# A change to a kernel

A Trainium2 kernel in raw Bass for eight cores. Each change is traced through the code before it is run; then its result is given, and at the end why.

## The inputs

From the reference program:

~~~python
D_MODEL = 1024
BATCH = 1
SEQ = 512
DEPTH = 2
N_EVEN = (DEPTH + 1) // 2
N_ODD = DEPTH // 2
D_FF = 2816
MIX_WIDTH = D_MODEL
ATTN_WIDTH = MIX_WIDTH // 2
DIFF_HEADS = 4
DIFF_HEAD_DIM = ATTN_WIDTH // (2 * DIFF_HEADS)
DIFF_V_DIM = 2 * DIFF_HEAD_DIM
POOL_WIDTH = MIX_WIDTH - ATTN_WIDTH
POOL_GROUPS = 4
POOL_GROUP_DIM = POOL_WIDTH // POOL_GROUPS
POOL_WINDOWS = (2, 4, 8, 16)
EVEN_IN = 3 * ATTN_WIDTH + POOL_WIDTH
CONV_WIDTH = 3
CONV_DIM = D_MODEL
Q_BLOCK = 128
EPS = 1e-6
kernel_name = "hybrid_diffattn_pool_shortconv_macaron"
_drawn_inputs = setup_inputs
def setup_inputs(seed: int = 0) -> dict:
    key = jax.random.key(seed)
    ks = iter(jax.random.split(key, 32))
    f32 = jnp.float32
    def nrm(shape, fan_in):
        return jax.random.normal(next(ks), shape, f32) * (fan_in ** -0.5)
    def gain(shape):
        return jnp.ones(shape, f32) + 0.05 * jax.random.normal(next(ks), shape, f32)
    return {
        "x": jax.random.normal(next(ks), (BATCH, SEQ, D_MODEL), f32),
        "ffn1_norm": gain((DEPTH, D_MODEL)),
        "ffn1_w_gate": nrm((DEPTH, D_MODEL, D_FF), D_MODEL),
        "ffn1_w_up": nrm((DEPTH, D_MODEL, D_FF), D_MODEL),
        "ffn1_w_down": nrm((DEPTH, D_FF, D_MODEL), D_FF),
        "ffn2_norm": gain((DEPTH, D_MODEL)),
        "ffn2_w_gate": nrm((DEPTH, D_MODEL, D_FF), D_MODEL),
        "ffn2_w_up": nrm((DEPTH, D_MODEL, D_FF), D_MODEL),
        "ffn2_w_down": nrm((DEPTH, D_FF, D_MODEL), D_FF),
        "mix_norm": gain((DEPTH, D_MODEL)),
        "even_w_in": nrm((N_EVEN, D_MODEL, EVEN_IN), D_MODEL),
        "even_w_out": nrm((N_EVEN, MIX_WIDTH, D_MODEL), MIX_WIDTH),
        "q_gain": gain((N_EVEN, DIFF_HEAD_DIM)),
        "k_gain": gain((N_EVEN, DIFF_HEAD_DIM)),
        "subln_gain": gain((N_EVEN, DIFF_V_DIM)),
        "lambda_q1": 0.1 * jax.random.normal(next(ks), (N_EVEN, DIFF_HEAD_DIM), f32),
        "lambda_k1": 0.1 * jax.random.normal(next(ks), (N_EVEN, DIFF_HEAD_DIM), f32),
        "lambda_q2": 0.1 * jax.random.normal(next(ks), (N_EVEN, DIFF_HEAD_DIM), f32),
        "lambda_k2": 0.1 * jax.random.normal(next(ks), (N_EVEN, DIFF_HEAD_DIM), f32),
        "w_pool": nrm((N_EVEN, POOL_GROUPS, POOL_GROUP_DIM, POOL_GROUP_DIM), POOL_GROUP_DIM),
        "pool_scale": gain((N_EVEN, POOL_WIDTH)),
        "odd_w_in": nrm((N_ODD, D_MODEL, 3 * CONV_DIM), D_MODEL),
        "conv_w": nrm((N_ODD, CONV_WIDTH, CONV_DIM), CONV_WIDTH),
        "odd_w_out": nrm((N_ODD, CONV_DIM, D_MODEL), CONV_DIM),
    }
def setup_inputs(seed=0):
    import zlib
    import numpy as np
    out = dict(_drawn_inputs(seed))
    spreads = {}
    factors = {'lambda_k2': 3.644}
    for name, (base, spread) in spreads.items():
        noise = np.random.default_rng([zlib.crc32(name.encode()), seed]).standard_normal(out[name].shape)
        drawn = base * np.exp(spread * noise) if base else spread * noise
        out[name] = __import__('jax').numpy.asarray(drawn.astype(out[name].dtype))
    for name, factor in factors.items():
        out[name] = (out[name] * factor).astype(out[name].dtype)
    return out
~~~

## The kernel

This version passes the check below. Parts that the changes do not touch are left out, as marked.

~~~python
from contextlib import ExitStack
import numpy as np
from concourse import mybir
F32 = mybir.dt.float32
F32R = mybir.dt.float32r
ALU = mybir.AluOpType
ACT = mybir.ActivationFunctionType
AX_X = mybir.AxisListType.X
CORES = 8
P = 128
D = 1024
T = 512
FF = 2816
NB = D // P
TB = T // P
FT = FF // P
GROUPS = (4, 3, 3, 3, 3, 3, 3)
HEADS = 4
HD = 64
# ... lines 20 to 25 left out
OWN = T // CORES
ROWS = OWN + CONV - 1
POOL_ROWS = ROWS + max(WINDOWS) - 1
UNIT = 8 * P
CHUNK = 512
HALVES = D // CHUNK
HALF_NB = NB // 2
CHUNKS = [(c, min(CHUNK, FF - c)) for c in range(0, FF, CHUNK)]
RAW = 20
GX_SLOTS = 8
X_SLOTS = 2
EXTRA = GX_SLOTS + X_SLOTS
SPLIT = 4
MORE_SPLIT = 3
LAG = 2
# ... lines 41 to 46 stand in the diff
U_K = FFN_UNITS
U_Q = U_K + 4
U_V = U_Q + 4
U_U = U_V + 4
U_EVEN_OUT = U_U + 4
U_FFN = [U_EVEN_OUT + 8, U_EVEN_OUT + 8 + FFN_UNITS]
U_ODD = U_FFN[1] + FFN_UNITS
U_ODD_OUT = U_ODD + 24
U_FFN.append(U_ODD_OUT + 8)
ODD_ORDER = (("c", 0), ("h", 0), ("c", 1), ("h", 1), ("b", 0), ("b", 1))
ODD_END = {which: U_ODD + 4 * (i + 1) for i, which in enumerate(ODD_ORDER)}
ODD_END["c", 0] += 2
UNITS = U_FFN[2] + FFN_UNITS
FFN_GU = 2 * NB * FF // UNIT
FFN_DOWN = FFN_UNITS - FFN_GU
FIRST_EXTRA = U_U + RAW
BEFORE_X = 10
FIRST_MORE = U_EVEN_OUT + 4
# ... lines 65 to 71 stand in the diff
COL_QGAIN = COL_PSCALE + HEADS
COL_KGAIN, COL_SUB, N_COLS = COL_QGAIN + 1, COL_QGAIN + 2, COL_QGAIN + 3
TURN_NORM = (2, 3, 4, 5)
FIRST_TILES = 2
FIRST_KS = ((0, 1), (2, 3), (4, 5), (6, 7))
WARM = 14
GATE_BANKS = (0, 2)
DOWN_BANKS = (4, 5, 6, 7)
SPREAD_BANK = 7
KV_BANK, Q_BANK, STAT_BANK, U_BANK = 0, 4, 5, 7
# ... lines 82 to 89 left out
PAIR_HEADS = 2
TURN_BANKS = (4, 5)
RES_BANKS = (6, 7)
# ... lines 93 to 99 left out
def down_order(tiles):
    early = range(len(DOWN_BANKS))
    return ([(m, k) for m in early for k in range(tiles - 1)] + [(m, tiles - 1) for m in early]
            + [(m, k) for m in range(len(DOWN_BANKS), NB) for k in range(tiles)])
def stream_plan():
# ... lines 105 to 107 left out
    def rows(name, layer, k, nk, col, width=CHUNK):
        units.append([(name, layer, k + j, col, width) for j in range(nk)])
    def chunk(name, layer, col, width=CHUNK, ks=(0, NB)):
        nk = UNIT // width
        for k in range(ks[0], ks[1], nk):
            rows(name, layer, k, nk, col, width)
    def ffn(which, layer):
        gate, up, down = (f"{which}_w_{kind}" for kind in ("gate", "up", "down"))
        for ks in ((0, HALF_NB), (HALF_NB, NB)):
            chunk(gate, layer, 0, CHUNK, ks)
            chunk(up, layer, 0, CHUNK, ks)
        for col, width in CHUNKS[1:]:
# ... lines 120 to 124 left out
        for ks in order:
            for n in range(HALVES):
                chunk(name, 0, n * CHUNK, CHUNK, ks)
    for q, n in enumerate(GROUPS):
# ... lines 129 to 136 left out
        tiles = [("ffn1_w_down", 0, first + k, m * P, P) for m, k in down_order(n)]
# ... lines 138 to 145 left out
    for which, half in ODD_ORDER:
# ... lines 147 to 156 left out
def raw_slots():
    slots, uses, before = [], [], []
    last, count = {}, {}
# ... lines 160 to 170 left out
        last[slot] = u
    return slots, uses, before
def split_slots():
    slots, before, counts, last = [], [], [], {}
    count, first = 0, None
    for u in range(UNITS):
# ... lines 177 to 179 left out
        else:
            if u < FIRST_MORE:
                slot = count % SPLIT
            else:
                first = count if first is None else first
                at = (count - first) % (SPLIT + MORE_SPLIT)
# ... lines 186 to 192 left out
def build(nc, x_in, stream, params, w_pool, lambdas, mask_in, windows_in, ident_in, pairs_in, halo_in, out):
    raw_slot, raw_use, slot_before = raw_slots()
    split_slot, split_before, split_count = split_slots()
    with ExitStack() as ctx:
        def sb(name, shape, dt=F32):
            return ctx.enter_context(nc.sbuf_tensor(name, shape, dt))
        def sem(name):
            return ctx.enter_context(nc.semaphore(name))
        with ExitStack() as later:
            def second_part(name, shape, dt=F32):
                return later.enter_context(nc.sbuf_tensor(name, shape, dt))
# ... lines 204 to 206 left out
        with ExitStack() as over_x:
            values = over_x.enter_context(nc.sbuf_tensor("values", [P, TB, T], F32))
            probs = over_x.enter_context(nc.sbuf_tensor("probs", [ROWS, 2, 2, T], F32))
        x = sb("x", [P, NB, T])
        with ExitStack() as over_h:
            def attention(name, shape):
                return over_h.enter_context(nc.sbuf_tensor(name, shape, F32))
# ... lines 214 to 220 left out
        with nc.sbuf_tensor("hs", [P, FT, 2, ROWS], F32R) as hs:
            pass
        with nc.sbuf_tensor("hs_pairs", [P, FT, 2, OWN], F32R) as hs_pairs:
            pass
        with nc.sbuf_tensor("kT", [P, HEADS, T], F32) as kT:
            pass
        R = sb("R", [P, T])
        acc = sb("acc", [P, T])
        gbuf = sb("gbuf", [P, T])
        ubuf = sb("ubuf", [P, T])
        squares = sb("squares", [P, 2, T])
        with nc.sbuf_tensor("gs_pairs", [P, NB, 2, OWN], F32R) as gs_pairs:
            pass
        with nc.sbuf_tensor("wT", [P, HEADS, TB, ROWS], F32) as wT:
            pass
# ... lines 236 to 241 stand in the diff
        with ExitStack() as over_tok:
            over_tok.enter_context(nc.sbuf_tensor("other_tok", [P, 3, CHUNK], F32))
            gx_own = over_tok.enter_context(nc.sbuf_tensor("gx_own", [P, NB, 2, POOL_ROWS], F32R))
        act_tok = sb("act_tok", [P, 2, CHUNK])
        hid_tok = sb("hid_tok", [P, 2, CHUNK])
        square_tok = sb("square_tok", [P, 2, CHUNK])
        u_tok = hid_tok[0:POOL_ROWS, 0, :]
        mask = act_tok[0:ROWS, 0, :]
        windows = act_tok[0:POOL_ROWS, 1, 0:HEADS * ROWS].rearrange("p (a n) -> p a n", n=ROWS)
        pairs = sb("pairs", [P, OWN])
        repeat = sb("repeat", [OWN, P])
# ... lines 253 to 270 left out
        zb = sb("zb", [P, HALVES, HALF_NB, ROWS])
        ps = ctx.enter_context(nc.psum_tensor("ps", [P, 8, T], F32))
# ... lines 273 to 294 left out
        (tok_new, tok_squared, tok_norm, xT_ps, g32_new, ghi_done, gs_ready, tok_silu,
         hid_new, hidT_ps, hs_hi, hs_ready, c_taken, z_new, b_taken, zT_ps, bT_ps, z_taken, conv_new, conv_hi,
         conv_ready, factor_ps, factor_ready, pair_gate, pair_up, pair_ps, pair_silu, pair_new, pair_hi,
         pair_ready, pair_low, step, pool_step) = (sem(n) for n in (
             "tok_new tok_squared tok_norm xT_ps g32_new ghi_done gs_ready tok_silu "
             "hid_new hidT_ps hs_hi hs_ready c_taken z_new b_taken zT_ps bT_ps z_taken conv_new conv_hi "
             "conv_ready factor_ps factor_ready pair_gate pair_up pair_ps pair_silu pair_new pair_hi "
             "pair_ready pair_low step pool_step").split())
        def raw_unit(u):
            slot = raw_slot[u]
            return raw[:, slot, :] if slot < RAW else raw_more[:, slot - RAW, :]
# ... lines 306 to 310 left out
        def splittable(u, used):
            return u < UNITS and (split_before[u] is None or split_before[u] < used)
# ... lines 313 to 315 left out
        def down_count(q, m):
            blocks = [(g, b) for g in range(q + 1) for b in range(NB) if g < q or b <= m]
            return sum(not down_last(g, b)[1] for g, b in blocks)
        def hidden_count(f, c):
            return len(CHUNKS) * f + c + 1
        def up_end(f, c):
            return U_FFN[f] + sum(2 * NB * width // UNIT for _, width in CHUNKS[:c + 1])
        def gate_end(f, c):
            return up_end(f, c) - (NB * CHUNKS[c][1] // UNIT if c else HALF_NB * CHUNK // UNIT)
        def turn_end(s, n):
# ... lines 326 to 331 stand in the diff
            return columns.unsqueeze(2).to_broadcast([P, columns.shape[1], width])
        block = ctx.enter_context(nc.Block())
        @block.sync
        def _(sp):
            def load(u):
                if slot_before[u] in WHOLE:
                    sp.wait_ge(w_used, slot_before[u] + 1)
                elif slot_before[u] is not None:
                    sp.wait_ge(lo_done, split_count[slot_before[u]])
# ... lines 341 to 344 left out
                sp.dma_start(raw_unit(u), stream[u]).then_inc(raw_in[raw_slot[u]], 16)
            def x_blocks(i):
                own = slice(X_BLOCKS[i], X_BLOCKS[i + 1])
                sp.dma_start(x[:, own, :], x_in[:, own, :]).then_inc(x_in_done[i], 16)
            sp.dma_start(raw_unit(0)[:, 0:CHUNK], stream[0, :, 0:CHUNK]).then_inc(first_half, 16)
            sp.dma_start(raw_unit(0)[:, CHUNK:], stream[0, :, CHUNK:]).then_inc(raw_in[raw_slot[0]], 16)
# ... lines 351 to 354 left out
            for dst, src in ((lam_rows[:, :, :], lambdas), (ident[:, :], ident_in), (mask, mask_in),
                             (windows, windows_in), (pool_w[:, :, :], w_pool), (halo[:, :], halo_in),
                             (pairs[:, :], pairs_in[:, 0:OWN]), (repeat[:, :], pairs_in[0:OWN, OWN:])):
                sp.dma_start(dst, src).then_inc(consts_in, 16)
            for u in range(4, UNITS):
                load(u)
            for n in range(HALVES):
                sp.wait_ge(tok_new, 2 * 4 + n + 1)
                sp.dma_start(out[:, n * CHUNK:(n + 1) * CHUNK],
                             x_tok[0:OWN, n * CHUNK:(n + 1) * CHUNK]).then_inc(stored, 16)
            sp.wait_ge(stored, 16 * HALVES)
        N_CONSTS = 8 * 16
        @block.gpsimd
        def _(pool):
# ... lines 369 to 371 left out
            for r in range(2):
# ... lines 373 to 377 left out
                for m in range(NB):
                    pool.wait_ge(sq_done, NB * r + m + 1)
                    pool.tensor_tensor(acc[:, :], acc[:, :], squares[:, m % 2, :],
                                       ALU.add).then_inc(sq_added, 1)
                    pool.wait_ge(sq_added, NB * r + m + 1)
            steps = [0]
            def then(instruction):
                steps[0] += 1
                instruction.then_inc(pool_step, 1)
                pool.wait_ge(pool_step, steps[0])
            def inverse_root(r, mean, total, count, power):
                then(pool.tensor_scalar(mean, total, 1.0 / count, EPS, ALU.mult, ALU.add))
# ... lines 390 to 392 left out
            for i in range(TB + 1):
                rows = P if i < TB else ROWS
                pool.wait_ge(qk_summed, i + 1)
                inverse_root(qk_rs[0:rows, i, :], qk_ms[0:rows, i, :], qk_ss[0:rows, i, :], HD,
                             minus_half[0:rows, :]).then_inc(qk_factors, 1)
            for i in range(HEADS // PAIR_HEADS):
                own = slice(i * PAIR_HEADS, (i + 1) * PAIR_HEADS)
                pool.wait_ge(o_summed, i + 1)
                inverse_root(o_rs[:, own], o_ms[:, own], o_ss[:, own], P,
                             minus_half[0:ROWS, 0:PAIR_HEADS]).then_inc(o_factors, 1)
            for s in range(len(TURN_NORM)):
                pool.wait_ge(tok_squared, 2 * s + 2)
                then(pool.tensor_tensor(ms1[:, :], ss[:, 0:1], ss[:, 1:2], ALU.add))
                inverse_root(R2[:, :], ms1[:, :], ms1[:, :], D, minus_half[0:ROWS, 0:1]).then_inc(tok_norm, 1)
        @block.tensor
        def _(pe):
            def wait_unit(u):
                if u in WHOLE:
# ... lines 411 to 418 stand in the diff
                pe.matmul(dst, hi, moving_lo, start=False, stop=False)
                return pe.matmul(dst, lo, moving_hi, start=False, stop=end)
            def row_product(dst, tokens_hi, tokens_lo, u, i, width, begin, end):
                hi, lo = (w[:, i * width:(i + 1) * width] for w in split_unit(u))
# ... lines 423 to 441 stand in the diff
                return u
            def row_units(bank, tokens, u, ks, n_k, width=CHUNK, rows=ROWS, first_k=0, last_k=None):
                per_unit = UNIT // width
                last_k = n_k - 1 if last_k is None else last_k
                for j, k in enumerate(range(*ks)):
                    if j % per_unit == 0:
# ... lines 448 to 454 stand in the diff
                    if j % per_unit == per_unit - 1:
                        done.then_inc(w_used, 1)
                        u += 1
                return u
            def square_sums(bank, signal):
                for tb in range(TB):
                    done = pe.matmul(ps[:, bank, tb:tb + 1], acc[:, tb * P:(tb + 1) * P], ones[:, 0:1],
                                     start=True, stop=True)
                done.then_inc(signal, 1)
            def first_tiles():
                banks = [tile_bank(t) + kind for t in range(FIRST_TILES) for kind in range(2)]
                hi, lo = split_unit(0)
                pe.wait_ge(hi_first, 1)
                pe.wait_ge(xhi_done, 1)
                for i, bank in enumerate(banks):
                    pe.matmul(ps[:, bank, :], hi[:, i * P:(i + 1) * P], gx[:, 0, 0, :], start=True, stop=False)
                pe.wait_ge(gx_ready, 1)
                for i, bank in enumerate(banks):
                    pe.matmul(ps[:, bank, :], hi[:, i * P:(i + 1) * P], gx[:, 0, 1, :], start=False, stop=False)
                pe.wait_ge(lo_first, 1)
                for i, bank in enumerate(banks):
                    pe.matmul(ps[:, bank, :], lo[:, i * P:(i + 1) * P], gx[:, 0, 0, :], start=False, stop=False)
                for u, ks in enumerate(FIRST_KS):
# ... lines 478 to 481 left out
                    for k in ks[u == 0:]:
                        pe.wait_ge(gx_ready, k + 1)
                        for i, bank in enumerate(banks):
                            done = tile_product(ps[:, bank, :], u, k % 2 * len(banks) + i,
# ... lines 486 to 498 left out
            def down(q, u0):
                tiles, per_unit = GROUPS[q], UNIT // P
                if q == 0:
                    pe.wait_ge(up_scaled, FIRST_TILES + 1)
                for i, (m, k) in enumerate(down_order(tiles)):
# ... lines 504 to 506 left out
                    if i % per_unit == 0:
                        wait_unit(u0 + i // per_unit)
# ... lines 509 to 525 left out
            def all_tokens(u0, j):
                wait_unit(u0 + j)
                ks = (2 * j, 2 * j + 1)
# ... lines 529 to 532 left out
                pe.wait_ge(gx_ready, NB + ks[1] + 1)
# ... lines 534 to 540 left out
            pe.wait_ge(up_scaled, FT)
# ... lines 542 to 556 left out
            def scores(hd):
                if hd:
                    pe.wait_ge(exp_done, hd)
                for c in range(2):
                    part = slice(c * HD, (c + 1) * HD)
# ... lines 562 to 620 left out
            def transpose_tokens(s, n):
                pe.wait_ge(tok_new, 2 * s + n + 1)
                for j in range(HALF_NB):
                    at = n * CHUNK + j * P
# ... lines 625 to 627 left out
            def first_chunks(s, u, banks, units=row_units, gs=gs):
                pe.wait_ge(g32_new if u in WHOLE else gs_ready, 2 * s + 1)
# ... lines 630 to 635 left out
                pe.wait_ge(g32_new if u in WHOLE else gs_ready, 2 * s + 2)
# ... lines 637 to 653 left out
            def ffn(f, s):
                u = first_chunks(s, U_FFN[f], (0, 1))
                for c in range(1, len(CHUNKS)):
                    if c >= 2:
                        pe.wait_ge(hid_new, hidden_count(f, c - 2))
                    width = CHUNKS[c][1]
# ... lines 660 to 662 left out
                last = len(CHUNKS) - 1
                pe.wait_ge(hs_ready, hidden_count(f, last - 2))
                u = row_units(RES_BANKS[0], hs, u, (0, 8), FT)
                transpose_hidden(f, last)
                pe.wait_ge(hs_ready, hidden_count(f, last - 1))
                u = row_units(RES_BANKS[0], hs, u, (8, 4 * last), FT)
                pe.wait_ge(hs_ready, hidden_count(f, last))
                u = row_units(RES_BANKS[0], hs, u, (4 * last, FT), FT)
                u = row_units(RES_BANKS[1], hs, u, (0, 6), FT)
                transpose_tokens(s + 1, 0)
                row_units(RES_BANKS[1], hs, u, (6, FT), FT)
            def add_pairs(c):
                pe.wait_ge(pair_up, c + 1)
                pe.wait_ge(pair_gate, c + 1)
                if c >= 2:
                    pe.wait_ge(pair_new, c - 1)
                for kind, src in enumerate((act_tok, hid_tok)):
                    for j in range(CHUNKS[c][1] // P):
                        at = kind * CHUNK // 2 + j * OWN
                        done = pe.matmul(ps[:, TURN_BANKS[c % 2], at:at + OWN], src[:, c % 2, j * P:(j + 1) * P],
                                         pairs[:, :], start=True, stop=True)
                done.then_inc(pair_ps, 1)
            def last_ffn(s):
                u = first_chunks(s, U_FFN[2], (0, 1), pair_units, gs_pairs)
                for c in range(1, len(CHUNKS)):
                    if c >= 2:
                        pe.wait_ge(pair_up, c - 1)
                        pe.wait_ge(pair_gate, c - 1)
                    width = CHUNKS[c][1]
                    u = pair_units(GATE_BANKS[c % 2], gs_pairs, u, (0, NB), NB, width)
                    add_pairs(c - 1)
                    pe.wait_ge(factor_ready, 1)
                    u = pair_units(GATE_BANKS[c % 2] + 1, gs_pairs, u, (0, NB), NB, width)
# ... lines 696 to 707 stand in the diff
                    done = pe.transpose(ps[:, OT_BANKS[i], hd * ROWS:(hd + 1) * ROWS],
                                        act_tok[0:ROWS, 0, hd * P:(hd + 1) * P], ident[0:ROWS, 0:ROWS])
                done.then_inc(oT_ps, 1)
            for i, (n, k) in enumerate(EVEN_OUT):
                if i == 0:
                    pe.wait_ge(pool_scaled, 1)
                if i == 2:
                    transpose_weights(3)
                if U_EVEN_OUT + i not in WHOLE:
# ... lines 717 to 726 left out
                row_units(RES_BANKS[n], ys, U_EVEN_OUT + i, (k, k + 2), NB, first_k=HALF_NB, last_k=HALF_NB - 1)
            ffn(0, 0)
            ffn(1, 1)
            def transpose_conv(half, bank, src, ready, done_sem):
                pe.wait_ge(ready, half + 1)
                for j in range(HALF_NB):
                    done = pe.transpose(ps[:, bank, j * ROWS:(j + 1) * ROWS],
                                        src[0:ROWS, half, j * P:(j + 1) * P], ident[0:ROWS, 0:ROWS])
# ... lines 735 to 746 left out
            transpose_conv(0, BT_BANK, square_tok, b_taken, bT_ps)
# ... lines 748 to 759 left out
        def _(act):
            rounded = [0]
            def ahead(used, before=UNITS):
                while rounded[0] < before and splittable(rounded[0], used):
                    u = rounded[0]
                    rounded[0] += 1
                    if u in WHOLE:
                        continue
                    act.wait_ge(raw_in[raw_slot[u]], 16 * (raw_use[u] + 1))
                    if split_before[u] is not None:
                        act.wait_ge(w_used, split_before[u] + 1)
                    act.activation(split_unit(u)[0], raw_unit(u), ACT.Copy).then_inc(hi_done, 1)
            def gain(norm, m):
                return cols[:, NB * norm + m:NB * norm + m + 1]
            def first_gx(m):
                if m in X_BLOCKS:
                    act.wait_ge(x_in_done[X_BLOCKS.index(m)], 16)
                act.activation(gx[:, m, 0, :], x[:, m, :], ACT.Copy, scale=gain(0, m)).then_inc(xhi_done, 1)
# ... lines 778 to 786 left out
            act.activation(split_unit(0)[0][:, 0:CHUNK], raw_unit(0)[:, 0:CHUNK], ACT.Copy).then_inc(hi_first, 1)
# ... lines 788 to 790 left out
            act.activation(split_unit(0)[0][:, CHUNK:], raw_unit(0)[:, CHUNK:], ACT.Copy).then_inc(hi_done, 1)
# ... lines 792 to 803 left out
            def hidden(t, slot, u):
                ahead(tile_end(t, u, 1))
                act.wait_ge(gate_scaled, t + 1)
                act.activation(gbuf[:, :], gbuf[:, :], ACT.Silu).then_inc(silu_done, 1)
                ahead(tile_end(t, u, 2))
                act.wait_ge(h_new, t + 1)
                act.activation(h[:, slot, 0, :], ubuf[:, :], ACT.Copy).then_inc(hhi_done, 1)
# ... lines 811 to 823 left out
            act.activation(gx_own[:, :, :, :].rearrange("p k a n -> p (k a) n"),
                           gx[:, :, :, 0:POOL_ROWS].rearrange("p k a n -> p (k a) n"),
                           ACT.Copy).then_inc(gx_own_ready, 1)
# ... lines 827 to 845 left out
            for n in range(HALVES):
                act.activation(x_tok[:, n * CHUNK:(n + 1) * CHUNK], ps[0:ROWS, X_OWN_BANK + n, :],
                               ACT.Copy).then_inc(x_own_ready, 1)
# ... lines 849 to 855 left out
            act.activation(qT[:, :, :], ps[:, QT_BANK, 0:HEADS * ROWS].rearrange("p (a n) -> p a n", n=ROWS),
                           ACT.Copy, scale=cols[:, COL_QGAIN:COL_QGAIN + 1]).then_inc(qT_ready, 1)
# ... lines 858 to 867 left out
            def take_weights(hd):
                act.wait_ge(wT_ps, hd + 1)
                act.activation(wT[:, hd, :, :],
                               ps[:, WT_BANKS[hd], 0:TB * ROWS].rearrange("p (a n) -> p a n", n=ROWS),
                               ACT.Copy).then_inc(wT_ready, 1)
            def take_heads(i):
                part = slice(i * PAIR_HEADS * P, (i + 1) * PAIR_HEADS * P)
# ... lines 875 to 878 left out
            def round_heads(i):
                act.wait_ge(oT_ps, i + 1)
                act.activation(ys[:, i * PAIR_HEADS:(i + 1) * PAIR_HEADS, 0, :],
                               ps[:, OT_BANKS[i], i * PAIR_HEADS * ROWS:(i + 1) * PAIR_HEADS * ROWS]
                               .rearrange("p (a n) -> p a n", n=ROWS), ACT.Copy, scale=sub_gain[:, 0:1]).then_inc(y_hi, 1)
# ... lines 884 to 906 left out
            act.activation(g32[:, 0:HEADS, :],
                           ps[:, POOL_BANK, 0:HEADS * ROWS].rearrange("p (a n) -> p a n", n=ROWS),
                           ACT.Copy).then_inc(pooled_ready, 1)
# ... lines 910 to 912 left out
            act.activation(ys[:, HEADS:NB, 0, :], g32[:, HEADS:NB, :], ACT.Copy).then_inc(pool_hi, 1)
# ... lines 914 to 920 left out
            def square_half(s, n):
                act.wait_ge(tok_new, 2 * s + n + 1)
                act.activation(square_tok[0:ROWS, n, :], x_tok[:, n * CHUNK:(n + 1) * CHUNK], ACT.Square,
                               accum_out=ss[:, n:n + 1]).then_inc(tok_squared, 1)
            def round_half(s, n):
                act.wait_ge(g32_new, 2 * s + n + 1)
                blocks = slice(n * HALF_NB, (n + 1) * HALF_NB)
                dst, rows = (gs_pairs, OWN) if s == 3 else (gs, ROWS)
                act.activation(dst[:, blocks, 0, :], g32[:, blocks, 0:rows], ACT.Copy).then_inc(ghi_done, 1)
            def turn(s, transposed, next_u):
                ahead(turn_end(s, 0) - LAG)
# ... lines 932 to 934 left out
                ahead(turn_end(s, 1) - LAG)
# ... lines 936 to 939 left out
            def take_hidden(f, c):
                act.wait_ge(hidT_ps, hidden_count(f, c))
                tiles = CHUNKS[c][1] // P
                act.activation(hs[:, 4 * c:4 * c + tiles, 0, :],
                               ps[:, TURN_BANKS[c % 2], 0:tiles * ROWS].rearrange("p (a n) -> p a n", n=ROWS),
                               ACT.Copy).then_inc(hs_hi, 1)
            def ffn(f, s):
                for c, (_, width) in enumerate(CHUNKS):
# ... lines 948 to 952 left out
                    act.activation(act_tok[0:ROWS, c % 2, 0:width], ps[0:ROWS, GATE_BANKS[c % 2], 0:width],
# ... lines 954 to 957 left out
                ahead(U_FFN[f] + FFN_GU + 4 - LAG)
                take_hidden(f, len(CHUNKS) - 1)
            def by_channel(kind, c):
                return ps[:, TURN_BANKS[c % 2], kind * CHUNK // 2:kind * CHUNK // 2 + CHUNKS[c][1] // 2]
            def last_ffn():
                def silu(c):
                    act.wait_ge(pair_ps, c + 1)
                    if c >= 2:
                        act.wait_ge(pair_new, c - 1)
                    act.activation(square_tok[:, 0, c % 2 * CHUNK // 2:c % 2 * CHUNK // 2 + CHUNKS[c][1] // 2],
                                   by_channel(0, c), ACT.Silu).then_inc(pair_silu, 1)
# ... lines 969 to 977 stand in the diff
                        ahead(end - LAG)
                        if c == 0 and kind == 0:
                            act.wait_ge(factor_ps, 1)
                            act.activation(R2_pairs[:, :], ps[:, FACTOR_BANK, 0:1], ACT.Copy).then_inc(factor_ready, 1)
                            act.wait_ge(factor_ready, 1)
                        act.wait_ge(w_used, end)
                        if c >= 2:
                            act.wait_ge(pair_ps, c - 1)
                        act.activation(dst[:, c % 2, 0:width], ps[:, GATE_BANKS[c % 2] + kind, 0:width],
                                       ACT.Copy, scale=R2_pairs[:, 0:1]).then_inc(taken, 1)
                        if c and kind == 0:
                            silu(c - 1)
                            ahead(end)
                            round_pairs(c - 1)
                down = U_FFN[2] + FFN_GU
                ahead(down + 4 - LAG)
                silu(len(CHUNKS) - 1)
# ... lines 995 to 1001 stand in the diff
                                   scale=0.5).then_inc(pair_low, 1)
            turn(0, U_EVEN_OUT + 7, U_FFN[0])
            ffn(0, 0)
            turn(1, U_FFN[0] + FFN_GU + FFN_DOWN // HALVES + 3, U_FFN[1])
            ffn(1, 1)
            turn(2, U_FFN[1] + FFN_GU + FFN_DOWN // HALVES + 3, U_ODD)
            def round_conv(half):
                act.wait_ge(conv_new, half + 1)
                act.activation(ys[:, half * HALF_NB:(half + 1) * HALF_NB, 0, 0:OWN],
                               g32[:, half * HALF_NB:(half + 1) * HALF_NB, 0:OWN], ACT.Copy).then_inc(conv_hi, 1)
            def take_c(half, end):
                ahead(end - LAG)
                act.wait_ge(w_used, end)
                act.wait_ge(tok_norm, 3)
                act.activation(act_tok[0:ROWS, half, :], ps[0:ROWS, ODD_BANKS[half][0], :], ACT.Copy,
                               scale=R2[:, 0:1]).then_inc(c_taken, 1)
            def take_b(half, end):
                ahead(end - LAG)
                act.wait_ge(w_used, end)
                act.activation(square_tok[0:ROWS, half, :], ps[0:ROWS, ODD_BANKS[half][2], :], ACT.Copy,
                               scale=R2[:, 0:1]).then_inc(b_taken, 1)
            def take_z(half):
                zT = ps[:, ZT_BANK, 0:HALF_NB * ROWS].rearrange("p (k n) -> p k n", n=ROWS)
                act.wait_ge(zT_ps, half + 1)
                act.activation(zb[:, half, :, CONV - 1:], zT[:, :, 0:OWN], ACT.Copy)
                act.activation(zb[:, half, :, 0:CONV - 1], zT[:, :, OWN:ROWS], ACT.Copy,
# ... lines 1028 to 1040 left out
            turn(3, U_ODD_OUT + 7, U_FFN[2])
            last_ffn()
        @block.vector
        def _(dve):
            steps = [0]
            def then(instruction):
                steps[0] += 1
                instruction.then_inc(step, 1)
                dve.wait_ge(step, steps[0])
            rest = [0]
            def ahead(used, before=UNITS):
                while rest[0] < before and splittable(rest[0], used):
                    rest_of_unit()
            def rest_of_unit():
                u = rest[0]
                rest[0] += 1
                if u not in WHOLE:
                    hi, lo = split_unit(u)
                    dve.wait_ge(hi_done, split_count[u])
                    dve.tensor_tensor(lo, raw_unit(u), hi, ALU.subtract).then_inc(lo_done, 1)
            def lead(end):
                ahead(end - LAG, end + LEAD)
            def rest_of_gx(r, m):
                dve.wait_ge(xhi_done, NB * r + m + 1)
                dve.scalar_tensor_tensor(gx[:, m, 1, :], x[:, m, :], cols[:, NB * r + m:NB * r + m + 1],
                                         gx[:, m, 0, :], ALU.mult, ALU.subtract).then_inc(gx_ready, 1)
# ... lines 1067 to 1086 left out
            dve.tensor_scalar(ms4[:, :], ps[:, SPREAD_BANK, 0:TB], 1.0 / D, EPS, ALU.mult,
                              ALU.add).then_inc(norm_ms, 1)
            ahead(2)
            dve.wait_ge(norm_root, 1)
            dve.tensor_tensor(gbuf[:, :].rearrange("p (a n) -> p a n", n=P),
                              ident[:, :].unsqueeze(1).to_broadcast([P, TB, P]),
                              Rc[:, :].unsqueeze(2).to_broadcast([P, TB, P]), ALU.mult).then_inc(norm_diagonal, 1)
# ... lines 1094 to 1096 left out
            def hidden(t, slot, u):
                bank = tile_bank(t)
                ahead(tile_end(t, u, 1) - LAG)
                dve.wait_ge(w_used, tile_end(t, u, 1))
                dve.tensor_tensor(gbuf[:, :], ps[:, bank, :], R[:, :], ALU.mult).then_inc(gate_scaled, 1)
                ahead(tile_end(t, u, 2) - LAG)
                dve.wait_ge(w_used, tile_end(t, u, 2))
                if t:
                    dve.wait_ge(h_ready, t)
                dve.tensor_tensor(ubuf[:, :], ps[:, bank + 1, :], R[:, :], ALU.mult).then_inc(up_scaled, 1)
                dve.wait_ge(up_scaled, t + 1)
                dve.wait_ge(silu_done, t + 1)
                dve.tensor_tensor(ubuf[:, :], ubuf[:, :], gbuf[:, :], ALU.mult).then_inc(h_new, 1)
                dve.wait_ge(h_new, t + 1)
                dve.wait_ge(hhi_done, t + 1)
                dve.tensor_tensor(h[:, slot, 1, :], ubuf[:, :], h[:, slot, 0, :],
                                  ALU.subtract).then_inc(h_ready, 1)
            for q, tiles in enumerate(GROUPS):
                for t in range(tiles):
                    hidden(sum(GROUPS[:q]) + t, t, U_GU[q] + 2 * t)
                for m in range(NB):
# ... lines 1118 to 1123 left out
                    dve.scalar_tensor_tensor(x[:, m, :], ps[:, DOWN_BANKS[(NB * q + m) % len(DOWN_BANKS)], :], 0.5,
                                             x[:, m, :], ALU.mult, ALU.add).then_inc(x_new, 1)
# ... lines 1126 to 1130 left out
            dve.tensor_scalar(ms4[:, :], ps[:, STAT_BANK, 0:TB], 1.0 / D, EPS, ALU.mult,
                              ALU.add).then_inc(rc_ms, 1)
# ... lines 1133 to 1138 left out
            def norm_qk(i, rows):
                by_head = qk_tok[0:rows, i, :].rearrange("p (a n) -> p a n", n=HD)
                dve.wait_ge(qk_factors, i + 1)
                dve.tensor_tensor(by_head, by_head,
                                  qk_rs[0:rows, i, :].unsqueeze(2).to_broadcast([rows, 2 * HEADS, HD]),
                                  ALU.mult).then_inc(qk_normed, 1)
# ... lines 1145 to 1158 left out
            def row_maxima(hd):
# ... lines 1160 to 1163 left out
                dve.tensor_scalar(nbias[:, hd % 2, :], mx[:, hd % 2, :], -HD ** -0.5, None,
                                  ALU.mult).then_inc(bias_ready, 1)
            def combine(hd):
# ... lines 1167 to 1171 left out
                dve.scalar_tensor_tensor(probs[:, hd % 2, 0, :], probs[:, hd % 2, 0, :], rec[:, hd % 2, 0:1],
                                         probs[:, hd % 2, 1, :], ALU.mult, ALU.add).then_inc(probs_ready, 1)
            def sum_heads(i):
                part = slice(i * PAIR_HEADS * P, (i + 1) * PAIR_HEADS * P)
# ... lines 1176 to 1179 left out
            def norm_heads(i):
                part = slice(i * PAIR_HEADS * P, (i + 1) * PAIR_HEADS * P)
                by_head = act_tok[0:ROWS, 0, part].rearrange("p (a n) -> p a n", n=P)
                dve.wait_ge(o_factors, i + 1)
                dve.tensor_tensor(by_head, by_head, o_rs[:, i * PAIR_HEADS:(i + 1) * PAIR_HEADS].unsqueeze(2)
                                  .to_broadcast([ROWS, PAIR_HEADS, P]), ALU.mult).then_inc(o_normed, 1)
            def rest_of_heads(i):
                own = slice(i * PAIR_HEADS, (i + 1) * PAIR_HEADS)
                dve.wait_ge(y_hi, i + 1)
                dve.scalar_tensor_tensor(ys[:, own, 1, :],
                                         ps[:, OT_BANKS[i], i * PAIR_HEADS * ROWS:(i + 1) * PAIR_HEADS * ROWS]
                                         .rearrange("p (a n) -> p a n", n=ROWS), sub_gain[:, 0:1],
                                         ys[:, own, 0, :], ALU.mult, ALU.subtract).then_inc(y_ready, 1)
# ... lines 1193 to 1208 left out
            dve.tensor_tensor(g32[:, HEADS:NB, :],
                              ps[:, POOL_BANK, 0:HEADS * ROWS].rearrange("p (a n) -> p a n", n=ROWS),
                              spread(cols[:, COL_PSCALE:COL_PSCALE + HEADS], ROWS), ALU.mult).then_inc(pool_scaled, 1)
# ... lines 1212 to 1226 left out
            def residual(s, n, coefficient):
                lead(turn_end(s, n))
                dve.wait_ge(w_used, turn_end(s, n))
                if s == 0:
                    dve.wait_ge(x_own_ready, 2)
                half = slice(n * CHUNK, (n + 1) * CHUNK)
                dve.scalar_tensor_tensor(x_tok[:, half], ps[0:ROWS, RES_BANKS[n], :], coefficient, x_tok[:, half],
                                         ALU.mult, ALU.add).then_inc(tok_new, 1)
            def split_half(s, n):
                blocks = slice(n * HALF_NB, (n + 1) * HALF_NB)
                at = NB * TURN_NORM[s] + n * HALF_NB
                dve.wait_ge(xT_ps, 2 * s + n + 1)
                dve.tensor_tensor(g32[:, blocks, :], xT(n), spread(cols[:, at:at + HALF_NB], ROWS),
                                  ALU.mult).then_inc(g32_new, 1)
                dve.wait_ge(g32_new, 2 * s + n + 1)
                dve.wait_ge(ghi_done, 2 * s + n + 1)
                dst, rows = (gs_pairs, OWN) if s == 3 else (gs, ROWS)
                dve.tensor_tensor(dst[:, blocks, 1, :], g32[:, blocks, 0:rows], dst[:, blocks, 0, :],
# ... lines 1245 to 1253 left out
            def split_hidden(f, c):
                tiles = CHUNKS[c][1] // P
                dve.wait_ge(hs_hi, hidden_count(f, c))
                dve.tensor_tensor(hs[:, 4 * c:4 * c + tiles, 1, :],
                                  ps[:, TURN_BANKS[c % 2], 0:tiles * ROWS].rearrange("p (a n) -> p a n", n=ROWS),
                                  hs[:, 4 * c:4 * c + tiles, 0, :], ALU.subtract).then_inc(hs_ready, 1)
            def ffn(f, s):
                dve.wait_ge(tok_norm, s + 1)
                for c, (_, width) in enumerate(CHUNKS):
# ... lines 1263 to 1268 left out
                    dve.wait_ge(tok_silu, count)
                    if count > 2:
                        dve.wait_ge(hidT_ps, count - 2)
                    dve.scalar_tensor_tensor(hid_tok[0:ROWS, c % 2, 0:width],
                                             ps[0:ROWS, GATE_BANKS[c % 2] + 1, 0:width], R2[:, 0:1],
                                             act_tok[0:ROWS, c % 2, 0:width], ALU.mult,
                                             ALU.mult).then_inc(hid_new, 1)
                ahead(U_FFN[f] + FFN_GU + 4 - LAG)
                split_hidden(f, len(CHUNKS) - 1)
# ... lines 1278 to 1294 stand in the diff
                    end = gate_end(2, c + 1) + PAIR_LEAD if c + 1 < len(CHUNKS) else down + LAST_LEAD
                    ahead(UNITS, end)
# ... lines 1297 to 1311 stand in the diff
            ffn(1, 1)
            turn(2, U_FFN[1] + FFN_GU + FFN_DOWN // HALVES + 3, U_ODD, 0.5)
            def gate_h(half, end):
                lead(end)
                dve.wait_ge(w_used, end)
                dve.wait_ge(tok_norm, 3)
                dve.wait_ge(c_taken, half + 1)
                dve.scalar_tensor_tensor(hid_tok[0:ROWS, half, :], ps[0:ROWS, ODD_BANKS[half][1], :], R2[:, 0:1],
                                         act_tok[0:ROWS, half, :], ALU.mult, ALU.mult).then_inc(z_new, 1)
            def convolve(half):
                total = g32[:, half * HALF_NB:(half + 1) * HALF_NB, 0:OWN]
                def tap(j):
                    at = COL_CONV + NB * j + half * HALF_NB
                    return spread(cols[:, at:at + HALF_NB], OWN)
                def conv_term(j):
                    return squares[:, j - 1, 0:HALF_NB * OWN].rearrange("p (k n) -> p k n", n=OWN)
                dve.wait_ge(z_taken, half + 1)
                for j in range(CONV):
                    term = conv_term(j) if j else total
                    done = dve.tensor_tensor(term, zb[:, half, :, j:j + OWN], tap(j), ALU.mult)
                then(done)
                for j in range(1, CONV):
                    then(dve.tensor_tensor(total, total, conv_term(j), ALU.add))
            def gate_conv(half):
                bT = ps[:, BT_BANK, 0:HALF_NB * ROWS].rearrange("p (k n) -> p k n", n=ROWS)
                blocks = slice(half * HALF_NB, (half + 1) * HALF_NB)
                dve.wait_ge(bT_ps, half + 1)
                dve.tensor_tensor(g32[:, blocks, 0:OWN], g32[:, blocks, 0:OWN], bT[:, :, 0:OWN],
                                  ALU.mult).then_inc(conv_new, 1)
                dve.wait_ge(conv_new, half + 1)
                dve.wait_ge(conv_hi, half + 1)
                dve.tensor_tensor(ys[:, blocks, 1, 0:OWN], g32[:, blocks, 0:OWN], ys[:, blocks, 0, 0:OWN],
# ... lines 1344 to 1361 left out
def lay_out(w):
    w = {name: np.asarray(a) for name, a in w.items()}
    stream = np.empty((UNITS, P, UNIT), np.float32)
    for u, blocks in enumerate(stream_plan()):
        at = 0
        for name, layer, k, col, width in blocks:
# ... lines 1368 to 1371 left out
    rows = [g.reshape(NB, P) for g in gains]
    rows += [w["conv_w"][0].reshape(CONV * NB, P), w["pool_scale"][0].reshape(HEADS, P)]
    rows += [np.tile(w[name][0], 2)[None] for name in ("q_gain", "k_gain")] + [w["subln_gain"]]
# ... lines 1375 to 1385 left out
    for core in range(CORES):
# ... lines 1387 to 1397 left out
        tokens = w["x"][0][order]
# ... lines 1399 to 1414 left out
~~~

## The check

Each version is built for the chip and then run in the instruction-level simulator with its race detector on. The run must end, and the outputs must be finite and agree with the reference within bounds. A version can fail by a data race, a semaphore race, a deadlock, NaN or inf, wrong values, a read of memory that it has not written, or a refusal by the build. The simulator fills memory that was never written with NaN and refuses most reads of bytes that still belong to an earlier tile.

## Change 1, to the kernel above

~~~diff
--- before.py
+++ after.py
@@ -41,6 +41,8 @@
 LEAD = 3
 PAIR_LEAD = 5
 LAST_LEAD = 7
+LAST_AHEAD = 6
+HID_FIRST = 16
 FFN_UNITS = 3 * D * FF // (P * UNIT)
 U_GU = [3 * sum(GROUPS[:q]) for q in range(len(GROUPS))]
 U_DOWN = [u + 2 * tiles for u, tiles in zip(U_GU, GROUPS)]
@@ -65,7 +67,10 @@
 MORE_OVER_H = 2
 WHOLE = {U_EVEN_OUT, U_EVEN_OUT + 1, U_FFN[0], U_FFN[0] + 4}
 WHOLE |= {U_ODD + u for u in (9, 14)} | {U_ODD_OUT + u for u in (1, 5)}
-WHOLE |= {U_FFN[2] + u for u in (1, 3, 4, 9, 17, 25, 33)}
+WHOLE |= {U_FFN[2] + u for u in (1, 3, 4, 6)}
+WHOLE |= {U_FFN[2] + u for u in range(2 * NB // 2, FFN_GU - 4) if u % 4 in (1, 2)}
+WHOLE |= {UNITS - FFN_DOWN + u for u in range(1, FFN_DOWN // HALVES, 2)}
+WHOLE |= {UNITS - u for u in range(2, FFN_DOWN // HALVES, 2)} | {UNITS - 1}
 N_NORMS = 6
 COL_CONV = N_NORMS * NB
 COL_PSCALE = COL_CONV + CONV * NB
@@ -236,6 +241,8 @@
         gs = sb("gs", [P, NB, 2, ROWS], F32R)
         with nc.sbuf_tensor("pool_w", [P, HEADS, P], F32) as pool_w:
             pass
+        with nc.sbuf_tensor("hid_first", [P, HID_FIRST, OWN], F32) as hid_first:
+            pass
         ys = sb("ys", [P, NB, 2, ROWS], F32R)
         g32 = sb("g32", [P, NB, ROWS])
         x_tok = sb("x_tok", [ROWS, D])
@@ -326,6 +333,11 @@
             if s in (0, 3):
                 return (U_EVEN_OUT, U_ODD_OUT)[s // 3] + 6 + 2 * n
             return U_FFN[{1: 0, 2: 1, 4: 2}[s]] + FFN_GU + (n + 1) * FFN_DOWN // HALVES
+        def hid32(k, tiles=1):
+            if k < HID_FIRST:
+                return hid_first[:, k:k + tiles, :]
+            at = (k - HID_FIRST) * OWN
+            return square_tok[:, 1, at:at + tiles * OWN].rearrange("p (a n) -> p a n", n=OWN)
         def xT(n):
             return ps[:, TURN_BANKS[n], 0:HALF_NB * ROWS].rearrange("p (k n) -> p k n", n=ROWS)
         def spread(columns, width):
@@ -411,8 +423,9 @@
                     pe.wait_ge(raw_in[raw_slot[u]], 16 * (raw_use[u] + 1))
                 else:
                     pe.wait_ge(lo_done, split_count[u])
-            def whole_product(dst, k, rows, u, i, width, begin, end):
-                return pe.matmul(dst, g32[:, k, 0:rows], raw_unit(u)[:, i * width:(i + 1) * width], start=begin, stop=end)
+            def whole_product(dst, tokens, u, i, width, begin, end, closed=False):
+                return pe.matmul(dst, tokens, raw_unit(u)[:, i * width:(i + 1) * width], start=begin, stop=end,
+                                 skip_group_check=closed)
             def tile_product(dst, u, i, moving_hi, moving_lo, begin, end):
                 hi, lo = (w[:, i * P:(i + 1) * P] for w in split_unit(u))
                 pe.matmul(dst, hi, moving_hi, start=begin, stop=False)
@@ -423,19 +436,25 @@
                 pe.matmul(dst, tokens_hi, hi, start=begin, stop=False)
                 pe.matmul(dst, tokens_hi, lo, start=False, stop=False)
                 return pe.matmul(dst, tokens_lo, hi, start=False, stop=end)
-            def pair_units(bank, tokens, u, ks, n_k, width=CHUNK):
+            def normed(k):
+                return g32[:, k, 0:OWN]
+            def hidden(k):
+                return hid32(k)[:, 0, :]
+            def pair_units(bank, tokens, u, ks, n_k, width=CHUNK, whole=normed, last_k=None):
                 per_unit = UNIT // width
+                last_k = n_k - 1 if last_k is None else last_k
                 dst = ps[:, bank, 0:width]
                 for j, k in enumerate(range(*ks)):
                     if j % per_unit == 0:
                         wait_unit(u)
                     if u in WHOLE:
-                        done = whole_product(ps[0:OWN, bank, 0:width], k, OWN, u, j % per_unit, width, False, False)
+                        done = whole_product(ps[0:OWN, bank, 0:width], whole(k), u, j % per_unit, width,
+                                             False, False, k > last_k)
                     else:
                         hi, lo = (w[:, j % per_unit * width:(j % per_unit + 1) * width] for w in split_unit(u))
                         both = tokens[:, k, :, :].rearrange("p a n -> p (a n)")
                         pe.matmul(dst, both, hi, start=k == 0, stop=False)
-                        done = pe.matmul(dst, both, lo, start=False, stop=k == n_k - 1)
+                        done = pe.matmul(dst, both, lo, start=False, stop=k == last_k)
                     if j % per_unit == per_unit - 1:
                         done.then_inc(w_used, 1)
                         u += 1
@@ -448,7 +467,7 @@
                         wait_unit(u)
                     dst, begin, end = ps[0:rows, bank, 0:width], k == first_k, k == last_k
                     if u in WHOLE:
-                        done = whole_product(dst, k, rows, u, j % per_unit, width, begin, end)
+                        done = whole_product(dst, g32[:, k, 0:rows], u, j % per_unit, width, begin, end)
                     else:
                         done = row_product(dst, tokens[:, k, 0, 0:rows], tokens[:, k, 1, 0:rows], u, j % per_unit,
                                            width, begin, end)
@@ -696,12 +715,12 @@
                 last = len(CHUNKS) - 1
                 for c in range(last):
                     pe.wait_ge(pair_ready, c + 1)
-                    u = pair_units(RES_BANKS[0], hs_pairs, u, (4 * c, 4 * c + 4), FT)
+                    u = pair_units(RES_BANKS[0], hs_pairs, u, (4 * c, 4 * c + 4), FT, whole=hidden)
                     if c == 1:
                         add_pairs(last)
                 pe.wait_ge(pair_ready, last + 1)
-                u = pair_units(RES_BANKS[0], hs_pairs, u, (4 * last, FT), FT)
-                pair_units(RES_BANKS[1], hs_pairs, u, (0, FT), FT)
+                u = pair_units(RES_BANKS[0], hs_pairs, u, (4 * last, FT), FT, whole=hidden)
+                pair_units(RES_BANKS[1], hs_pairs, u, (0, FT), FT, whole=hidden, last_k=FT - 5)
             def transpose_heads(i):
                 pe.wait_ge(o_normed, i + 1)
                 for hd in range(i * PAIR_HEADS, (i + 1) * PAIR_HEADS):
@@ -969,9 +988,8 @@
                 def round_pairs(c):
                     tiles = CHUNKS[c][1] // P
                     act.wait_ge(pair_new, c + 1)
-                    act.activation(hs_pairs[:, 4 * c:4 * c + tiles, 0, :],
-                                   square_tok[:, 1, c % 2 * CHUNK // 2:c % 2 * CHUNK // 2 + CHUNKS[c][1] // 2]
-                                   .rearrange("p (a n) -> p a n", n=OWN), ACT.Copy).then_inc(pair_hi, 1)
+                    act.activation(hs_pairs[:, 4 * c:4 * c + tiles, 0, :], hid32(4 * c, tiles),
+                                   ACT.Copy).then_inc(pair_hi, 1)
                 for c, (_, width) in enumerate(CHUNKS):
                     for kind, (end, dst, taken) in enumerate(((gate_end(2, c), act_tok, pair_gate),
                                                               (up_end(2, c), hid_tok, pair_up))):
@@ -995,7 +1013,7 @@
                 ahead(down + 4)
                 round_pairs(len(CHUNKS) - 1)
                 for n in range(HALVES):
-                    end = turn_end(4, n)
+                    end = turn_end(4, n) - 2 * n
                     ahead(end - LAG)
                     act.wait_ge(w_used, end)
                     act.activation(act_tok[0:OWN, n, :], ps[OWN:2 * OWN, RES_BANKS[n], :], ACT.Copy,
@@ -1278,17 +1296,19 @@
             def last_ffn():
                 def multiply(c):
                     part = slice(c % 2 * CHUNK // 2, c % 2 * CHUNK // 2 + CHUNKS[c][1] // 2)
+                    tiles = CHUNKS[c][1] // P
                     dve.wait_ge(pair_silu, c + 1)
-                    dve.tensor_tensor(square_tok[:, 1, part],
-                                      ps[:, TURN_BANKS[c % 2], CHUNK // 2:CHUNK // 2 + CHUNKS[c][1] // 2],
-                                      square_tok[:, 0, part], ALU.mult).then_inc(pair_new, 1)
+                    dve.tensor_tensor(hid32(4 * c, tiles),
+                                      ps[:, TURN_BANKS[c % 2], CHUNK // 2:CHUNK // 2 + CHUNKS[c][1] // 2]
+                                      .rearrange("p (a n) -> p a n", n=OWN),
+                                      square_tok[:, 0, part].rearrange("p (a n) -> p a n", n=OWN),
+                                      ALU.mult).then_inc(pair_new, 1)
                 def rest_of_pairs(c):
-                    part = slice(c % 2 * CHUNK // 2, c % 2 * CHUNK // 2 + CHUNKS[c][1] // 2)
                     tiles = CHUNKS[c][1] // P
                     dve.wait_ge(pair_new, c + 1)
                     dve.wait_ge(pair_hi, c + 1)
                     dve.tensor_tensor(hs_pairs[:, 4 * c:4 * c + tiles, 1, :],
-                                      square_tok[:, 1, part].rearrange("p (a n) -> p a n", n=OWN),
+                                      hid32(4 * c, tiles),
                                       hs_pairs[:, 4 * c:4 * c + tiles, 0, :], ALU.subtract).then_inc(pair_ready, 1)
                 down = U_FFN[2] + FFN_GU
                 for c in range(len(CHUNKS)):
@@ -1297,15 +1317,14 @@
                     multiply(c)
                     ahead(UNITS, end + 2)
                     rest_of_pairs(c)
-                ahead(UNITS)
                 for n in range(HALVES):
                     half = slice(n * CHUNK, (n + 1) * CHUNK)
+                    ahead(UNITS, turn_end(4, n) + LAST_AHEAD)
+                    dve.wait_ge(pair_low, n + 1)
+                    then(dve.tensor_tensor(x_tok[0:OWN, half], x_tok[0:OWN, half], act_tok[0:OWN, n, :], ALU.add))
                     dve.wait_ge(w_used, turn_end(4, n))
-                    then(dve.scalar_tensor_tensor(x_tok[0:OWN, half], ps[0:OWN, RES_BANKS[n], :], 0.5,
-                                                  x_tok[0:OWN, half], ALU.mult, ALU.add))
-                    dve.wait_ge(pair_low, n + 1)
-                    dve.tensor_tensor(x_tok[0:OWN, half], x_tok[0:OWN, half], act_tok[0:OWN, n, :],
-                                      ALU.add).then_inc(tok_new, 1)
+                    dve.scalar_tensor_tensor(x_tok[0:OWN, half], ps[0:OWN, RES_BANKS[n], :], 0.5, x_tok[0:OWN, half],
+                                             ALU.mult, ALU.add).then_inc(tok_new, 1)
             turn(0, U_EVEN_OUT + 7, U_FFN[0], 1.0)
             ffn(0, 0)
             turn(1, U_FFN[0] + FFN_GU + FFN_DOWN // HALVES + 3, U_FFN[1], 0.5)
~~~

### Trace

1. The hunks, in order.
 - Constants `LAST_AHEAD = 6` and `HID_FIRST = 16`.
 - `WHOLE` (fp32 units) grows inside the last FFN.
 - `hid_first`, F32 `[P, 16, OWN]`, an overlay opened and closed just before `ys`.
 - `hid32` maps tiles 0-15 to `hid_first` and 16-21 to `square_tok[:, 1]`.
 - `whole_product` takes its stationary operand and `closed`.
 - `pair_units` gains `whole` and `last_k`; `row_units` adapts its call.
 - The down loops pass `whole=hidden`; the second half has `last_k=FT - 5`.
 - ACT `round_pairs` reads `hid32`.
 - ACT's last read waits for `turn_end(4, n) - 2 * n`.
 - DVE `multiply` and `rest_of_pairs` use `hid32`.
 - DVE's tail drops `ahead(UNITS)`, bounds its lead and swaps the two additions.

2. Unit numbers. `UNIT` = 1024, so a 512-wide unit holds two k tiles. An FFN has 66 units: `FFN_GU` = 44, `FFN_DOWN` = 22, 11 per half. Relative to `U_FFN[2]`, the whole units are 1, 3, 4, 6, then 9, 10, 13, 14 ... 37, 38. In the down part (d0-d21) they are d1, d3, d5, d7, d9, then d12, d14, d16, d18, d20 and d21.

3. Does any accumulation group begin or end on a whole unit, which passes `False, False`? Chunk 0: gate is units 0, 1, 4, 5; up is 2, 3, 6, 7. Starts 0 and 2 and ends 5 and 7 are split. Chunk 1: gate 8-11, up 12-15, with only the middle two whole. Chunk 4 ends at 39, split. The last chunk, 256 wide, uses 40-43, all split. Down half 0 starts at d0 and ends at d10 (k 20, 21), both split. Half 1 starts at d11 and its last split unit is d19: k = 2*(19-11) = 16, 17. `last_k` = 22-5 = 17 matches. Every group opens and closes on a 128-row split product.

4. What of k = 18-21 after that stop? They run with `start=False` and `skip_group_check=True` on `ps[0:OWN, 7]`. The Trainium skill's PSUM page says that a matmul without `first_mm` adds where the bit is set and that `last_mm` has no effect; d11 set those bits on all columns. The sums are added properly. The builder's acceptance of the keyword is not visible in the printed code.

5. Whole operands. Gate and up units use `g32[:, k, 0:OWN]`, F32, the earlier form. Unit 6 reads k 4, 5, after `pe.wait_ge(g32_new if u in WHOLE else gs_ready, 2 * s + 2)` for unit 4, so `g32` is complete. The wait protecting unit 5's split operand lies in left-out lines, but unit 5's kind is unchanged. Down units use `hid32(k)[:, 0, :]`: 64 columns, F32 against F32 `raw_unit`, output on partitions 0-63. Shapes agree.

6. Who writes `hid32` before PE? `multiply(c)` writes `hid32(4 * c, tiles)`: c = 0 gives tiles 0-3, c = 3 gives 12-15, c = 4 gives `square_tok[:, 1, 0:256]`, c = 5 (two tiles) columns 256-383. No range straddles the two buffers, and all 22 tiles stay live. PE waits `pair_ready, c + 1`, incremented by `rest_of_pairs(c)` after its `pair_new` wait. The second half follows all six.

7. Does `hid_first` trample live data? It takes 16*64*4 = 4096 bytes where `ys` follows with 8*2*66*4 = 4224, so it lies inside `ys` and costs no peak space. The final `ys` readers are odd-out products. DVE passed `w_used >= turn_end(3, 1)` = `U_ODD_OUT + 8` in `residual`, and matmuls complete in order, before `multiply(0)`. Nothing printed writes `ys` afterwards. `square_tok[:, 1]` was last used by `square_half(3, 1)`, an ACT instruction long before; `multiply(4)` waits `pair_silu`, which comes from later strictly ordered ACT work. Closed.

8. Could wider rounding deadlock? ACT takes a unit when `split_before[u] < used`, waiting for `w_used`. Assuming the seven split slots rotate as `(count - first) % 7` suggests, the split sequence ends 35, 36, 39, 40-43, d0, d2, d4, d6, d8, d10, d11, d13, d15, d17, d19. The predecessors of d13, d15, d17 and d19 are d0, d2, d4, d6. Skipping whole units moves predecessors earlier. Middle trip: before `multiply(c)` DVE takes units below `gate_end(2, c+1) + 5`, then `+7` before `rest_of_pairs`; ACT runs `ahead(end)` before `round_pairs`, covering predecessors below `gate_end`, and the furthest unit `+6` has one at `-1` or earlier. Satisfied.

9. The end of the last loop. `ahead(down + 4 - LAG)` before `silu(5)` reaches d13 and waits until d0 is consumed. PE runs d0-d3 before `add_pairs(last)`; they need `pair_ready` 1 and 2 and low parts of d0, d2. DVE's c = 4 trip has `end` = 42+5 = 47, covering d0 and d2. So PE passes d0 without `silu(5)`. `ahead(down + 4)` likewise waits for d2, also before that point. No cycle appears.

10. The tail without `ahead(UNITS)`. For n = 0 the bound is UNITS-11+6 = UNITS-5, so low parts through d16 are made; their high parts need d0 and d2 consumed. ACT's n = 0 call has `used` = down+9 and rounds even d19, after d6. DVE then waits `pair_low` 1 and `w_used` UNITS-11, both needing only d0-d10. For n = 1 the bound exceeds UNITS, so d17 and d19 are split before the `pair_low` 2 wait. ACT waits UNITS-2, which is exactly d19 done. The sequence drains.

11. Does releasing raw slots by `w_used` starve loads? With 20+10 slots active by then (the exact map is left out), load u waits for a unit about 30 earlier, while rounding reaches some 14 ahead of `used`. PE has already passed that unit.

12. Is ACT's early read of bank 7 a collision? It reads `ps[OWN:2 * OWN, 7]`, partitions 64-127, while PE writes partitions 0-63 for d20 and d21. The PSUM page measures different quadrants of one bank as clean. The high rows are final after d19, since whole products never touch them. DVE reads rows 0-63 only after UNITS.

13. Swapped additions: `then` on the `act_tok` addition makes DVE wait on `step` before the second operation reads `x_tok`. `tok_new` goes on that second operation, so the store sees the final sum. The 0.5 factors stay on both terms. `act_tok[n]` is overwritten only after PE's d10, past every `add_pairs` read.

14. Forecast: no fault in the printed lines. The riskiest new access is ACT's read of bank 7 during d20-d21; the `end = turn_end(4, n) - 2 * n` wait together with the separate quadrants closes it. Remaining doubt is the group check and the hidden slot lines.

Verdict before the run: it passes the check (chance of passing: 82 in 100).

### Result

The version passed the check. It also gave the right result on a Trainium2 chip.

## Why change 1 passed

A near version read memory that it had not written, or went out of bounds:

~~~text
RuntimeError: Attempt to read data for sbuf tensor gs_pairs (id: 27) accessed memory that's potentially conflicting with
  - hid32 (line 240, 
~~~

From that version to this one (the hunks that bear on the fault; 5 others are left out):

~~~diff
--- before.py
+++ after.py
@@ -43,4 +43,5 @@
 LAST_LEAD = 7
 LAST_AHEAD = 6
+HID_FIRST = 16
 FFN_UNITS = 3 * D * FF // (P * UNIT)
 U_GU = [3 * sum(GROUPS[:q]) for q in range(len(GROUPS))]
@@ -238,8 +239,8 @@
         with nc.sbuf_tensor("wT", [P, HEADS, TB, ROWS], F32) as wT:
             pass
-        with nc.sbuf_tensor("hid32", [P, FT, OWN], F32) as hid32:
-            pass
         gs = sb("gs", [P, NB, 2, ROWS], F32R)
         with nc.sbuf_tensor("pool_w", [P, HEADS, P], F32) as pool_w:
+            pass
+        with nc.sbuf_tensor("hid_first", [P, HID_FIRST, OWN], F32) as hid_first:
             pass
         ys = sb("ys", [P, NB, 2, ROWS], F32R)
@@ -333,4 +334,9 @@
                 return (U_EVEN_OUT, U_ODD_OUT)[s // 3] + 6 + 2 * n
             return U_FFN[{1: 0, 2: 1, 4: 2}[s]] + FFN_GU + (n + 1) * FFN_DOWN // HALVES
+        def hid32(k, tiles=1):
+            if k < HID_FIRST:
+                return hid_first[:, k:k + tiles, :]
+            at = (k - HID_FIRST) * OWN
+            return square_tok[:, 1, at:at + tiles * OWN].rearrange("p (a n) -> p a n", n=OWN)
         def xT(n):
             return ps[:, TURN_BANKS[n], 0:HALF_NB * ROWS].rearrange("p (k n) -> p k n", n=ROWS)
@@ -1289,5 +1299,5 @@
                     tiles = CHUNKS[c][1] // P
                     dve.wait_ge(pair_silu, c + 1)
-                    dve.tensor_tensor(hid32[:, 4 * c:4 * c + tiles, :],
+                    dve.tensor_tensor(hid32(4 * c, tiles),
                                       ps[:, TURN_BANKS[c % 2], CHUNK // 2:CHUNK // 2 + CHUNKS[c][1] // 2]
                                       .rearrange("p (a n) -> p a n", n=OWN),
~~~

What decides the pass is where the 22 hidden tiles lie while PE still reads `gs_pairs`. By the code's scoping, `gs_pairs`, `wT` and `gs` begin at one address. `gs_pairs` takes 8·2·64·4 = 4096 bytes, and `gs` takes 8·2·66·4 = 4224.

The near version opened `hid32` as `[P, FT, OWN]` at that same address: 5632 bytes, covering all of `gs_pairs`. There `multiply(0)` writes tiles 0 to 3, 1024 bytes, over blocks 0 and 1 of `gs_pairs`. Later chunks' gate and up products still read those blocks in `pair_units`. The message names both tensors, the read of `gs_pairs` and the conflicting `hid32`; that `multiply(0)` is the first writer to collide is likely.

Here `hid_first` opens after `gs`, at the start of `ys`. Its 16·64·4 = 4096 bytes fit in the 4224 of `ys`, whose last readers finish by `U_ODD_OUT + 8`, before `multiply(0)`. `if k < HID_FIRST:` sends tiles 16 to 21 to `square_tok[:, 1]`, columns 0 to 383 of 512. With all 22 tiles, 5632 bytes would run past `ys` into `g32`; no run of that layout is shown. The chip run also gave the right result.

The trace in hindsight. The forecast was right. Step 7 decided it: `hid_first` has 4096 bytes against 4224 for `ys`, and the odd-out readers are done by `U_ODD_OUT + 8`. It never named `gs_pairs`, the tensor the near version hit, though placing the buffer inside `ys` excludes it. Step 8's predecessors recount correctly: d13, d15, d17, d19 follow d0, d2, d4, d6.

Step 4 left open whether the builder takes `skip_group_check`; the pass settles that. Step 8's slot rotation, step 11's raw-slot supply and part of step 5's wait order rested on left-out lines; the run ended without deadlock. For step 12 the chip result agrees with the PSUM page on separate quadrants.

To carry over. When a change keeps a buffer live longer in an overlay, add up its bytes from its start address, and check every other tensor opened at that address or reached by those bytes for readers that are still to come.
